# A change to a kernel

A Trainium2 kernel in Tile. Each change is traced through the code before it is run; then its result is given, and at the end why.

## The inputs

From the reference program:

~~~python
D_MODEL = 1024
BATCH = 1
SEQ = 2048
DEPTH = 1
W_RWKV = D_MODEL // 2
HD_RWKV = 64
H_RWKV = W_RWKV // HD_RWKV
LORA_DECAY = 32
LORA_ICLR = 32
LORA_GATE = 96
GN_EPS = 64e-5
W_GLA = D_MODEL - W_RWKV
DV_GLA = 128
H_GLA = W_GLA // DV_GLA
DK_GLA = DV_GLA // 2
LORA_GK = 16
GK_NORMALIZER = 16.0
GLA_CHUNK = 64
GLA_EPS = 1e-5
D_FF = ((8 * D_MODEL // 3 + 255) // 256) * 256
RMS_EPS = 1e-6
RWKV_SPLITS = (W_RWKV, W_RWKV, W_RWKV, LORA_DECAY, LORA_ICLR, LORA_GATE)
GLA_SPLITS = (H_GLA * DK_GLA, H_GLA * DK_GLA, W_GLA, W_GLA, LORA_GK)
D_RWKV_IN = sum(RWKV_SPLITS)
D_GLA_IN = sum(GLA_SPLITS)
D_IN = D_RWKV_IN + D_GLA_IN
kernel_name = "hymba_rwkv7_gla_swiglu"
_first_inputs = setup_inputs
_narrow_inputs = setup_inputs
~~~

The reference program's inputs, by name, type and shape:

~~~text
x: float32 [1, 2048, 1024]
rms1_g: float32 [1, 1024]
w_in: float32 [1, 1024, 3248]
mu_shift: float32 [1, 1696]
decay_base: float32 [1, 512]
decay_up: float32 [1, 32, 512]
iclr_base: float32 [1, 512]
iclr_up: float32 [1, 32, 512]
gate_up: float32 [1, 96, 512]
k_k: float32 [1, 512]
k_a: float32 [1, 512]
r_k: float32 [1, 8, 64]
lnx_w: float32 [1, 512]
lnx_b: float32 [1, 512]
gk_up: float32 [1, 16, 256]
gk_bias: float32 [1, 256]
gla_norm_g: float32 [1, 128]
w_out: float32 [1, 1024, 1024]
rms2_g: float32 [1, 1024]
ffn_gate: float32 [1, 1024, 2816]
ffn_up: float32 [1, 1024, 2816]
ffn_down: float32 [1, 2816, 1024]
final_g: float32 [1024]
~~~

## The kernel

This version passes the check below. Parts that the changes do not touch are left out, as marked.

~~~python
from contextlib import ExitStack
import heapq
import itertools
import math
import numpy as np
import concourse.bass as bass
import concourse.tile as tile
from concourse import mybir
F32 = mybir.dt.float32
F32R = mybir.dt.float32r
BF16 = mybir.dt.bfloat16
I32 = mybir.dt.int32
AF = mybir.ActivationFunctionType
ALU = mybir.AluOpType
PSUM = bass.MemoryType.PSUM
DRAM = bass.MemoryType.DRAM
D = 1024
KT = D // 128
D_FF = 2816
NF = D_FF // 128
BLK = 512
NCH = BLK // 64
NPR = BLK // 128
HP = 4
NZ = 26
CDEC = math.exp(-0.5)
RMS_EPS = 1e-6
GN_EPS = 64e-5
GLA_EPS = 1e-5
ZR, ZK, ZV, ZL, ZG, ZQ, ZKG, ZVG, ZOG = 0, 4, 8, 12, 13, 14, 16, 18, 22
V_MU, V_DB, V_IB, V_KK, V_KA, V_RK, V_LW, V_LB, V_GB, V_NG, V_G1 = 0, 14, 18, 22, 26, 30, 34, 38, 42, 44, 45
NV = 53
C_ID, C_MS, C_MI, C_CA, C_SEL, C_ONE, C_CEN, C_DEL = 0, 128, 192, 256, 384, 386, 514, 642
NC_ = 642 + 256
# ... lines 35 to 41 left out
    same = (p // 64)[:, None] == (p // 64)[None, :]
# ... lines 43 to 51 left out
class Order:
    HOP = 70.0
    AHEAD = 400.0
    def __init__(self, nc):
        self.nc = nc
        self.free = {}
        self.written, self.read = {}, {}
        self.old, self.tags = {}, {}
        self.done, self.locks = {}, {}
        self.at = 0
        self.f32r = self.ln = False
        self.live = {}
        self.n = 0
    def pool(self, p):
        return Slots(self, p)
    def cost(self, i):
# ... lines 68 to 151 left out
    def check(self):
        tags = {}
        for x, (tag, a, b, bufs) in self.live.items():
            if a is not None:
                tags.setdefault((tag, bufs), []).append((a, b, x))
        for (tag, bufs), l in tags.items():
            ev = sorted([(a, 1, x) for a, b, x in l] + [(b + 0.5, -1, x) for a, b, x in l])
            c, held = 0, []
            for _, d, x in ev:
                c += d
                held = held + [x] if d > 0 else [y for y in held if y != x]
                assert c <= bufs, (tag, bufs, held)
    def run(self, streams):
        q = [[0.0, n, name, gen, filler] for n, (name, gen, filler) in enumerate(streams)]
        waiting = {}
        while q:
# ... lines 168 to 183 left out
            elif isinstance(r, str):
# ... lines 185 to 187 left out
                else:
                    waiting.setdefault(r, []).append(s)
            elif r[0] == "set":
                t = max(s[0], end, pe if s[4] else 0.0)
# ... lines 192 to 196 left out
            elif r[0] == "lock":
                if self.locks.get(r[1]):
                    waiting.setdefault(("lock", r[1]), []).append(s)
                else:
                    self.locks[r[1]] = s[2]
# ... lines 202 to 215 left out
class Slots:
    def __init__(self, order, pool):
        self.order, self.pool = order, pool
    def tile(self, shape, dtype, name, tag=None, bufs=None):
        kw = {} if bufs is None else {"bufs": bufs}
        if tag is not None:
            kw["tag"] = tag
        t = self.pool.tile(shape, dtype, name=name, **kw)
        o = self.order
        key = (id(self.pool), tag or name)
        x = t.tensor.name
        l = o.tags.setdefault(key, [])
        if bufs:
            o.live[x] = [key[1], None, None, bufs]
            if len(l) >= bufs:
                p = l[-bufs]
                o.old[x] = lambda: max(o.written.get(p, (0.0,))[0], o.read.get(p, (0.0,))[0]) + o.HOP
        l.append(x)
        return t
class K:
    def __init__(self, tc, T, ins, out, mix_out=None):
        self.tc, self.nc, self.T, self.I, self.out = tc, tc.nc, T, ins, out
        self.mix_out = mix_out
    def build(self):
        tc, nc = self.tc, self.nc
        with ExitStack() as ctx:
            self.dram = ctx.enter_context(tc.tile_pool(name="dram", bufs=1, space=DRAM))
            self.mix = self.mix_out if self.mix_out is not None else \
                self.dram.tile([self.T // 128, 128, KT, 128], F32, name="mix")
            self.small = ctx.enter_context(tc.tile_pool(name="small", bufs=2))
            self.base = ctx.enter_context(tc.tile_pool(name="base", bufs=1))
            self.phase_a(ctx)
            self.phase_b()
    def rsqrt(self, x, n, name):
        y = self.small.tile([128, n], F32, name=name + "_y")
        t = self.small.tile([128, n], F32, name=name + "_t")
        self.newton(x, y, t)
        return y
    def newton(self, x, y, t):
        nc = self.nc
        nc.vector.tensor_scalar(out=y.bitcast(I32), in0=x.bitcast(I32), scalar1=-0.5, scalar2=float(0x5F3759DF),
                                op0=ALU.mult, op1=ALU.add)
        for _ in range(3):
            nc.vector.tensor_tensor(out=t, in0=y, in1=y, op=ALU.mult)
            nc.vector.scalar_tensor_tensor(out=t, in0=t, scalar=-0.5, in1=x, op0=ALU.mult, op1=ALU.mult)
            nc.vector.scalar_tensor_tensor(out=y, in0=t, scalar=1.5, in1=y, op0=ALU.add, op1=ALU.mult)
# ... lines 262 to 264 left out
    def row_rs(self, ss, keep=None):
        nc = self.nc
        x = self.small.tile([128, 1], F32, name="rn_x")
        nc.vector.tensor_tensor(out=x, in0=ss[:, 0:1], in1=ss[:, 1:2], op=ALU.add)
        nc.vector.tensor_scalar(out=x, in0=x, scalar1=1.0 / D, scalar2=RMS_EPS, op0=ALU.mult, op1=ALU.add)
        y = self.small.tile([128, 1], F32, name="rn_y") if keep is None else keep
        t = self.small.tile([128, 1], F32, name="rn_t")
# ... lines 272 to 277 left out
    def row_scale(self, x, junk, keep=None):
        nc = self.nc
        ss = self.small.tile([128, 2], F32, name="rn_ss")
        for i in range(2):
            nc.scalar.activation(out=junk, in_=x[:, i * 512:i * 512 + 512], func=AF.Square, accum_out=ss[:, i:i + 1])
        return self.row_rs(ss, keep)
    def phase_a(self, ctx):
        tc, nc, I = self.tc, self.nc, self.I
        self.ca = ca = ctx.enter_context(tc.tile_pool(name="ca", bufs=1))
        self.s = ctx.enter_context(tc.tile_pool(name="s", bufs=2))
        self.pp = ctx.enter_context(tc.tile_pool(name="pp", bufs=1, space=PSUM))
        self.hs = self.dram.tile([self.T, D], F32, name="hs")
        self.ssb = self.base.tile([128, self.T // 128, 2], F32, name="ssb")
        self.rsb = self.base.tile([128, self.T // 128], F32, name="rsb")
        self.g2 = self.base.tile([128, KT], F32, name="g2")
        self.n2, self.nb_, self.wf = {}, {}, []
        self.x0 = []
        for k in range(KT):
            x = self.s.tile([128, NPR, 128], F32, name="xk", **self.X0[k])
            nc.sync.dma_start(out=x, in_=self.xcols(0, k))
            self.x0.append(x)
        self.ident = self.base.tile([128, 128], F32, name="ident")
        nc.sync.dma_start(out=self.ident, in_=self.I["cst"][:, C_ID:C_ID + 128])
        nc.sync.dma_start(out=self.g2, in_=I["g2"])
        self.vec = vec = ca.tile([128, NV], F32, name="vec")
        nc.sync.dma_start(out=vec, in_=I["vec"])
        cst = ca.tile([128, C_ONE - 128 + 128], F32, name="cst")
        nc.sync.dma_start(out=cst[:, 0:C_ONE - 128], in_=I["cst"][:, 128:C_ONE])
        nc.sync.dma_start(out=cst[:, C_ONE - 128:], in_=I["cst"][:, C_CEN:C_CEN + 128])
        raw = self.s.tile([128, 128 + 256], F32, name="cst_raw", tag="ta", bufs=5)
# ... lines 308 to 312 left out
        self.dlt = ca.tile([128, 256], BF16, name="dlt")
        nc.scalar.copy(out=self.dlt, in_=raw[:, 128:])
        self.one = ca.tile([128, 128], F32R, name="one")
        nc.scalar.copy(out=self.one, in_=raw[:, 0:128])
        self.scn = ca.tile([128, NCH, 64], BF16, name="scn")
# ... lines 318 to 320 left out
        self.om = ca.tile([128, 14], F32, name="om")
        nc.vector.tensor_scalar(out=self.om, in0=vec[:, V_MU:V_MU + 14], scalar1=-1.0, scalar2=1.0,
                                op0=ALU.mult, op1=ALU.add)
        self.hv = ca.tile([128, NV], F32, name="hv")
        nc.vector.tensor_scalar(out=self.hv, in0=vec, scalar1=0.5, scalar2=None, op0=ALU.mult)
        self.oka = ca.tile([128, 4], F32, name="oka")
        nc.vector.tensor_scalar(out=self.oka, in0=self.hv[:, V_KA:V_KA + 4], scalar1=-1.0, scalar2=1.0,
                                op0=ALU.mult, op1=ALU.add)
        self.tu = ca.tile([128, 8, 64], F32, name="tu")
        nc.gpsimd.memset(self.tu, 0.0)
        self.cr = ca.tile([128, 14], F32, name="cr")
        nc.gpsimd.memset(self.cr, 0.0)
        self.S = []
        for hp in range(HP):
            pair = [ca.tile([128, 128], F32, name=f"S{hp}_{i}") for i in range(2)]
# ... lines 336 to 339 left out
        for j in range(2):
            t = ca.tile([128, 128], F32, name=f"SG{j}")
# ... lines 342 to 351 left out
    def stacks(self):
        nc = self.nc
        def stack(name, n, order):
            raw = self.s.tile([96, n], F32, name="wst_raw", tag="ta", bufs=5)
            for i in range(3):
                nc.sync.dma_start(out=raw[32 * i:32 * i + 32, :], in_=self.I[name])
            w = self.s.tile([96, n], F32R, name="w_" + name, bufs=1)
            nc.scalar.copy(out=w, in_=raw)
            lo = slice(32 * order, 32 * order + 32)
            nc.vector.tensor_tensor(out=w[lo, :], in0=raw[lo, :], in1=w[lo, :].bitcast(F32), op=ALU.subtract)
            return w
# ... lines 363 to 365 left out
        self.wg = self.ca.tile([96, 512], F32, name="wg")
        nc.sync.dma_start(out=self.wg, in_=self.I["gup"])
    SEQZ = [ZL, ZK, ZR, ZV, ZQ, ZKG, ZVG, ZK + 1, ZR + 1, ZV + 1, ZVG + 1, ZG, ZOG, ZK + 2, ZR + 2, ZV + 2, ZOG + 1,
            ZQ + 1, ZKG + 1, ZK + 3, ZR + 3, ZV + 3, ZVG + 2, ZVG + 3, ZOG + 2, ZOG + 3]
    SEQL = [ZL, ZK, ZR, ZV, ZQ, ZKG, ZVG, ZK + 1, ZR + 1, ZV + 1, ZVG + 1, ZK + 2, ZR + 2, ZV + 2, ZG, ZOG,
            ZK + 3, ZR + 3, ZV + 3, ZOG + 1, ZQ + 1, ZKG + 1, ZVG + 2, ZVG + 3, ZOG + 2, ZOG + 3]
    def streams(self):
        nb = self.T // BLK
        def each(f, m):
            for b in range(nb):
                for i in range(m):
                    yield from f(b, i)
        return [("b", each(self.stage_b, HP), False), ("a2", each(self.stage_a2, HP), False),
                ("e", self.evac(nb), False), ("w", self.weights(nb), False), ("x", self.rows(nb), False), ("p", self.prep_a(nb, 0), False), ("p", self.prep_a(nb, 1), False),
                ("a", each(self.stage_a, HP), False), ("g", each(self.gmix, 2), False),
                ("ow", self.out_w(nb), False), ("om", self.out_m(nb), False), ("oe", self.out_e(nb), False), ("fw", self.ffn_w(nb), False), ("np", self.prep_l(nb), False), ("nt", self.prep_t(nb), False),
                ("z", itertools.chain(self.zmm(nb), self.out_mm(nb)), True)]
    X0 = [dict(tag="xb", bufs=4)] * 4 + [dict(tag="gq", bufs=1), dict(tag="gkk", bufs=1)] + [dict(tag="gso", bufs=2)] * 2
    def xcols(self, b, k):
        xb = self.I["x"][b * BLK:(b + 1) * BLK, :].rearrange("(j p) d -> p j d", p=128)
        return xb[:, :, k * 128:(k + 1) * 128]
    def pt(self, tag, name, shape, bufs=1):
        return self.pp.tile(shape, F32, name=name, tag=tag, bufs=bufs)
    def zd(self, name, shape, i):
        return self.pt(f"zd{i % 2}", name, shape)
    def ma(self, name, shape):
        return self.pt("ma", name, shape, 2)
    def mb(self, name, shape):
        return self.pt("mb", name, shape)
    def mg(self, name, shape):
        return self.pt("mg", name, shape)
    def tz(self, name):
        return self.s.tile([128, BLK], F32, name=name, tag="tz", bufs=3)
    def ta(self, name):
        return self.s.tile([128, BLK], F32, name=name, tag="ta", bufs=5)
    def tb(self, name):
        return self.s.tile([128, BLK], F32, name=name, tag="tb", bufs=2)
    def tg(self, name):
        return self.s.tile([128, BLK], F32, name=name, tag="tg", bufs=2)
    def rms(self, ss):
        nc = self.nc
        s1 = self.small.tile([128, NPR], F32, name="ss1")
        nc.vector.tensor_reduce(out=s1, in_=ss, op=ALU.add, axis=mybir.AxisListType.X)
        nc.vector.tensor_scalar(out=s1, in0=s1, scalar1=1.0 / D, scalar2=RMS_EPS, op0=ALU.mult, op1=ALU.add)
        return self.rsqrt(s1, NPR, "rn0")
    def nstat0(self):
        nc = self.nc
        ss = self.small.tile([128, NPR, KT], F32, name="ss0", bufs=1)
# ... lines 414 to 423 left out
    def nstat(self, b):
        nc = self.nc
        ss = self.small.tile([128, NPR, 2], F32, name="ss", bufs=1)
        for j in range(NPR):
            for i in range(2):
                x = self.s.tile([128, 512], F32, name="x", tag="xb", bufs=4)
                r0 = b * BLK + j * 128
                nc.sync.dma_start(out=x, in_=self.I["x"][r0:r0 + 128, 512 * i:512 * i + 512])
                yield
                nc.scalar.activation(out=x, in_=x, func=AF.Square, accum_out=ss[:, j, i:i + 1])
                yield
        return self.rms(ss)
    def rows(self, nb):
        nc = self.nc
        self.xs, self.nhl = {}, {}
        for b in range(nb):
            if b:
                yield f"pt{b - 1}.{KT - 1}"
                yield f"pt{b - 1}.{KT - 2}"
                rs = yield from self.nstat(b)
            else:
                rs = self.nstat0()
                yield
            x = self.x0 if not b else []
            def load(k):
                t = self.s.tile([128, NPR, 128], F32, name="xk", tag="xb", bufs=4)
                nc.sync.dma_start(out=t, in_=self.xcols(b, k))
                x.append(t)
            if b:
                for k in range(4):
                    load(k)
                yield
            for k in range(KT):
                if k % 2:
                    for j in range(NPR):
                        nc.scalar.activation(out=x[k][:, j, :], in_=x[k][:, j, :], func=AF.Copy, scale=rs[:, j:j + 1])
                else:
                    nc.vector.tensor_tensor(out=x[k], in0=x[k], in1=rs.unsqueeze(2).to_broadcast([128, NPR, 128]),
                                            op=ALU.mult)
                self.xs[b, k] = x[k]
                yield ("set", f"xs{b}.{k}")
                if b and 2 < k < KT - 1:
                    yield f"pt{b}.{k - 3}"
                    load(k + 1)
                    yield
                if not b and k == 3:
                    self.stacks()
                    yield
    def prep_a(self, nb, odd):
        nc = self.nc
        for b in range(nb):
            for k in range(odd, KT, 2):
                yield f"xs{b}.{k}"
                x = self.xs.pop((b, k))
                if not odd:
                    if b:
                        yield f"zk{b - 1}.{k // 2}"
                    self.nhl[b, k] = [self.s.tile([128, 2, BLK], F32R, name=n, bufs=4) for n in ("nh", "nl")]
# ... lines 482 to 503 left out
    def weights(self, nb):
# ... lines 505 to 507 left out
        for b in range(nb):
            for i, ct in enumerate(self.SEQL if b == nb - 1 else self.SEQZ):
                src = self.I["win"][ct].rearrange("p (k c) -> p k c", k=KT)
                raws = []
                for h in range(2):
                    raw = self.s.tile([128, 4, 128], F32, name="w_raw", bufs=2)
# ... lines 514 to 519 left out
                whi = self.s.tile([128, KT, 128], F32R, name="w_hi", bufs=2)
                wlo = self.s.tile([128, KT, 128], F32R, name="w_lo", bufs=2)
# ... lines 522 to 573 left out
    def shift(self, ps, i, rows=128):
        nc = self.nc
        sh = self.s.tile([128, BLK + 1], F32, name="sh", bufs=1)
        nc.gpsimd.tensor_copy(out=sh[0:rows, 0:1], in_=self.cr[0:rows, i:i + 1])
        nc.scalar.activation(out=sh[0:rows, 1:], in_=ps[0:rows], func=AF.Copy,
                             scale=self.vec[0:rows, V_MU + i:V_MU + i + 1])
        yield
        nc.gpsimd.tensor_copy(out=self.cr[0:rows, i:i + 1], in_=sh[0:rows, BLK:BLK + 1])
        return sh
    def shifted(self, ps, i, o, rows=128):
        sh = yield from self.shift(ps, i, rows)
        self.nc.vector.scalar_tensor_tensor(out=o[0:rows], in0=ps[0:rows], scalar=self.om[0:rows, i:i + 1],
                                            in1=sh[0:rows, 0:BLK], op0=ALU.mult, op1=ALU.add)
    def lora_l(self, b, ps, used):
# ... lines 588 to 596 left out
        dw, da, dg = [self.s.tile([96, BLK], F32R, name=n, bufs=1) for n in ("dw", "da", "dg")]
        self.lo["dw", b], self.lo["da", b], self.lo["dg", b] = dw, da, dg
        for src, dst, same, lo in ((th[0:32], dw, 0, 2), (t1[32:64], da, 1, 2), (t1[64:96], dg, 2, 1)):
# ... lines 600 to 606 left out
    def lora_g(self, b, ps, used):
        nc = self.nc
        t2 = self.tz("lor")
        yield from self.shifted(ps, 13, t2, rows=96)
        yield used
        if b:
            yield f"b{b * HP - 1}"
        sg = self.lo["sg", b] = self.s.tile([96, BLK], F32, name="sg", bufs=1)
        nc.scalar.activation(out=sg, in_=t2[0:96], func=AF.Tanh, scale=0.5)
        yield
        nc.vector.tensor_scalar(out=sg, in0=sg, scalar1=0.5, scalar2=0.5, op0=ALU.mult, op1=ALU.add)
        yield ("set", f"g{b}")
    def rkv_z(self, b, ct, ps, used):
# ... lines 620 to 622 left out
        if ct == ZK + hp:
            if n > 1:
                yield f"a{n - 2}"
            o = self.s.tile([128, BLK], F32, name="k", bufs=2)
# ... lines 627 to 629 left out
        elif ct == ZR + hp:
            o = self.rkv[n][0] = self.s.tile([128, BLK], F32, name="r", bufs=2)
            yield from self.shifted(ps, hp, o)
            yield used
        else:
            sh = yield from self.shift(ps, 8 + hp)
            v = self.rkv[n][2] = self.s.tile([128, NPR, 2, 64], F32, name="v", bufs=2)
# ... lines 637 to 645 left out
    def decay_g(self, b, j):
# ... lines 647 to 669 left out
        pc = self.small.tile([128, NCH], F32, name="gpc", bufs=2)
        nc.gpsimd.tensor_copy(out=pc.unsqueeze(2), in_=c3(eb)[:, :, 63:64])
        self.dec = pc, eb, m
    def gla_z(self, b, ct, ps, used):
        nc, s = self.nc, self.s
        i = b * 2 + (ct - ZQ if ct < ZKG else ct - ZKG if ct < ZVG else (ct - ZVG) // 2 if ct < ZOG else (ct - ZOG) // 2)
        if ct < ZKG:
            if i:
                yield f"gm{i - 1}"
            q = s.tile([128, BLK], F32, name="gq", bufs=1)
# ... lines 680 to 682 left out
        elif ct < ZVG:
            k = s.tile([128, BLK], F32, name="gkk", bufs=1)
# ... lines 685 to 687 left out
        elif ct < ZOG:
            h = (ct - ZVG) % 2
            if not h:
                self.V = s.tile([128, 2, NPR, 128], F32, name="gV", bufs=1)
            V = self.V
# ... lines 693 to 705 left out
        else:
# ... lines 707 to 709 left out
            so = s.tile([128, BLK], F32, name="gso", bufs=2)
# ... lines 711 to 716 left out
    WRAW = [[("w_raw", 2)] * 2 + [("w_dup", 1), ("w_iup", 1), ("dw", 1), ("da", 1), ("k", 2), ("r", 2)],
            [("w_raw", 2)] * 2 + [("gq", 1), ("gkk", 1)] + [("gso", 2)] * 2 + [("tg", 2)] * 2]
    def jobs(self, nb):
        n, m = (nb - 1) * NPR, nb * NPR
        return [(t, 0, 0) for t in range(n)] + [(t, 1, 1) for t in range(m)] + [(t, 0, 2) for t in range(n, m)]
    def out_w(self, nb):
# ... lines 723 to 725 left out
        for x in range(3):
            raws = []
            for k in range(KT):
# ... lines 729 to 733 left out
                raw = self.s.tile([128, 512], F32, name="wo_raw", tag=tag, bufs=bufs)
# ... lines 735 to 740 left out
            def sub(k):
                h, l = self.wo[x, k]
                eng = nc.vector if k % 2 else nc.gpsimd
                eng.tensor_tensor(out=l, in0=raws[k], in1=h.bitcast(F32), op=ALU.subtract)
            for k in range(KT):
                if not k % 2:
                    if x < 2:
                        yield f"ok{k // 2}" if x else f"zk{b}.{k // 2}"
                        pair = [self.s.tile([128, 2, BLK], F32R, name="wo", tag=t, bufs=4) for t in ("nh", "nl")]
                    else:
                        pair = [self.bt("W2", "wo", [128, 2, BLK], F32R) for _ in range(1 if k == KT - 2 else 2)]
                        if k == KT - 2:
                            pair.append([self.s.tile([128, BLK], F32R, name="wo", tag="k", bufs=2) for _ in range(2)])
# ... lines 754 to 762 left out
    def out_m(self, nb):
# ... lines 764 to 767 left out
        for n, (t, _, _) in enumerate(self.jobs(nb)):
# ... lines 769 to 772 left out
            for i in range(2):
                raw = self.s.tile([128, 4, 128], F32, name="mraw", tag="xb", bufs=4)
# ... lines 775 to 780 left out
            mh, ml = [self.s.tile([128, KT, 128], F32R, name=m, tag=g, bufs=2) for m, g in (("mh", "w_hi"), ("ml", "w_lo"))]
# ... lines 782 to 807 left out
    def out_e(self, nb):
        nc = self.nc
        yield "evac"
        junk = self.s.tile([128, BLK], F32, name="osq", tag="dg", bufs=1)
        for n, (t, d, x) in enumerate(self.jobs(nb)):
            r = slice(t * 128, t * 128 + 128)
            c = slice(d * 512, d * 512 + 512)
            h = self.s.tile([128, 512], F32, name="hx", tag="tz", bufs=3)
# ... lines 816 to 826 left out
    def rscale(self, b):
        nc = self.nc
        bs = slice(b * NPR, b * NPR + NPR)
        s1, s2 = self.ssb[:, bs, 0], self.ssb[:, bs, 1]
        nc.vector.tensor_tensor(out=s1, in0=s1, in1=s2, op=ALU.add)
        nc.vector.tensor_scalar(out=s1, in0=s1, scalar1=1.0 / D, scalar2=RMS_EPS, op0=ALU.mult, op1=ALU.add)
        self.newton(s1, self.rsb[:, bs], s2)
# ... lines 834 to 874 left out
    def ffn_w(self, nb):
# ... lines 876 to 881 left out
        g = self.s.tile([128, D], F32, name="raw", tag="bk", bufs=1)
# ... lines 883 to 887 left out
        for i in range(2):
            yield from self.wsplit(g[:, i * 512:i * 512 + 512], "wg", nc.vector)
    def xload(self, half, k, i, n):
        r0 = half * 1024 + n * 512
        hb = self.hs[r0:r0 + 512, :].rearrange("(j p) d -> p j d", p=128)
        x = self.bt("xr", "hk", [128, 4, 128])
        kk = k + 4 * i
        self.nc.sync.dma_start(out=x, in_=hb[:, :, kk * 128:(kk + 1) * 128])
        return x
    def xturn(self, half, k, i, n, x, psum, cls):
        nc = self.nc
        b = half * 2 + n
# ... lines 900 to 920 left out
    def xsums(self, k):
        nc = self.nc
        X = {(i, n): self.X.pop((k, i, n)) for i in range(2) for n in range(2)}
        for c, o, a, b in (("T1", (0, 0), (0, 1), (0, 0)), ("T3", (0, 1), (1, 1), (0, 1)),
                           ("T2", (1, 1), (1, 1), (0, 0)), ("T4", (1, 0), (1, 0), (1, 1))):
            nc.gpsimd.tensor_tensor(out=X[o], in0=X[a], in1=X[b], op=ALU.subtract)
            yield None, None
            yield c, X[o]
    def xsplit(self, c, k, src):
        nc = self.nc
        if k < 2:
            h, l = [self.bt("n2", "n2", [128, 512], F32R) for _ in range(2)]
        else:
            hl = self.bt("n4", "n2", [128, 2, 512], F32R)
            h, l = hl[:, 0], hl[:, 1]
        nc.scalar.copy(out=h, in_=src)
        yield
        nc.vector.tensor_tensor(out=l, in0=src, in1=h.bitcast(F32), op=ALU.subtract)
        self.n2[c, k] = h, l
        yield
    def wsplit(self, src, name, eng):
        nc = self.nc
        hl = self.bt("W", name, [128, 2, 512], F32R)
        nc.scalar.copy(out=hl[:, 0], in_=src)
        yield
        eng.tensor_tensor(out=hl[:, 1], in0=src, in1=hl[:, 0].bitcast(F32), op=ALU.subtract)
        self.wf.append(hl)
        yield
    def stage_a(self, b, hp):
# ... lines 950 to 956 left out
        hs = slice(hp * 128, (hp + 1) * 128)
        Pm = s.tile([128, NCH, 65], F32, name="Pm", bufs=3)
        nc.gpsimd.memset(Pm[:, :, 0:1], 1.0)
        c3 = lambda ap: ap.rearrange("p (c t) -> p c t", t=64)
        p4 = lambda ap: ap.rearrange("p (a x t) -> p a x t", x=2, t=64)
        u = self.ma("u", [128, BLK])
        nc.tensor.matmul(out=u, lhsT=self.wd_s[:, hs], rhs=self.lo["dw", b], start=True, stop=True)
        u2 = self.ma("u", [128, BLK])
        nc.tensor.matmul(out=u2, lhsT=self.wa_s[:, hs], rhs=self.lo["da", b], start=True, stop=True)
# ... lines 966 to 985 left out
        rin = self.small.tile([128, NPR, 2], F32, name="rin")
# ... lines 987 to 1006 left out
        bk = s.tile([128, NPR, 4, 64], F32, name="bk", bufs=1)
# ... lines 1008 to 1011 left out
        art = s.tile([128, 4 * NPR + 1, 64], F32, name="ar", bufs=2)
# ... lines 1013 to 1020 left out
        uv = [s.tile([128, 2, 2, 128], F32, name="uv", bufs=4) for _ in range(2)]
# ... lines 1022 to 1031 left out
        e = s.tile([128, 2, NPR, 2, 64], F32, name="e", bufs=1)
        br = [s.tile([128, 4, 4, 64], F32, name="br", bufs=4) for _ in range(2)]
# ... lines 1034 to 1063 left out
        prh = self.s.tile([128, BLK], F32R, name="prh", tag="ta", bufs=5)
        prl = self.s.tile([128, BLK], F32R, name="prl", tag="ta", bufs=5)
        nc.scalar.copy(out=prh, in_=pr)
# ... lines 1067 to 1074 left out
        bv = s.tile([128, BLK], F32, name="bv", bufs=2)
# ... lines 1076 to 1080 left out
    def stage_a2(self, b, hp):
# ... lines 1082 to 1086 left out
        ed = s.tile([128, 32, 8], F32, name="ed", tag="lt", bufs=1)
# ... lines 1088 to 1092 left out
        ln = s.tile([128, 32, 32], F32, name="ln", bufs=1)
        nc.vector.transpose(out=ln, in_=ed.unsqueeze(2).to_broadcast([128, 32, 4, 8]))
        R = s.tile([128, NPR, 2, 2, 64], F32, name="R", bufs=2)
# ... lines 1096 to 1100 left out
        nc.scalar.copy(out=R[:, :, 0].rearrange("p a h d -> p a (h d)"), in_=atp)
        lm = s.tile([128, 32, 8], F32, name="lm", bufs=1)
        nc.gpsimd.tensor_copy(out=lm, in_=self.dlt.rearrange("p (k i) -> p k i", i=8))
        lt = s.tile([128, 32, 8], F32, name="lt", bufs=1)
# ... lines 1105 to 1121 left out
        ui = s.tile([128, 8, 32], F32, name="ui", tag="lt", bufs=1)
        nc.vector.transpose(out=ui.rearrange("p a (i x) -> p i x a", x=4), in_=lm.rearrange("p k i -> p i k"))
        W = s.tile([128, 8, 32], F32, name="W", tag="lm", bufs=1)
        nc.vector.transpose(out=W.rearrange("p a k -> p (a k)"), in_=ui.rearrange("p a k -> p (a k)"))
        yield 1500.0
        up = lambda par: slice(64 * par, 64 * par + 32)
        lw = lambda par: slice(64 * par + 32, 64 * par + 64)
        tu = self.tu
        ps = self.mb("zt", [128, 2, 8, 32])
# ... lines 1131 to 1150 left out
        X = R
# ... lines 1152 to 1166 left out
        ar = art[:, :4 * NPR].rearrange("p (a x) t -> p a x t", x=4)
        nc.scalar.copy(out=ar[:, :, 0:4:3, :], in_=wtp.rearrange("p a (x t) -> p a x t", x=2))
        self.ab[n_] = (Pm, ar, uv, X)
        yield ("set", f"x{n_}")
    def stage_b(self, b, hp):
# ... lines 1172 to 1175 left out
        Pm, ar, uv, X = self.ab.pop(n)
        br, bv = self.bb.pop(n)
        col = lambda base: self.vec[:, base + hp:base + hp + 1]
        hs = slice(hp * 128, (hp + 1) * 128)
        S = self.S[hp]
        y = self.tb("y").rearrange("p (a v) -> p a v", v=128)
        for c in range(NCH):
# ... lines 1183 to 1191 left out
            st = s.tile([128, 128], F32, name="st", bufs=1)
            nc.scalar.activation(out=st, in_=so, func=AF.Copy, scale=Pm[:, c, 64:65])
            yield
            nc.vector.tensor_tensor(out=uvc[q], in0=yp[q, c % 4], in1=X[q, j, 1].rearrange("p h v -> p (h v)"),
                                    op=ALU.add)
            yield
            for h in range(2):
                nc.tensor.matmul(out=ch[:, c % 4, h, :],
                                 lhsT=br[c // 4][:, c % 4, 2 * h:2 * h + 2, :].rearrange("p x t -> p (x t)"),
# ... lines 1201 to 1214 left out
                for x in range(2):
                    r = slice(64 - 64 * x, 128 - 64 * x)
                    nc.vector.tensor_tensor(out=yj[r], in0=yp[r, x:4:2, :], in1=yj[r], op=ALU.add)
            yield
        yield ("set", f"bc{n}")
        sq = self.pt("yp", "ysq", [128, BLK])
        nc.scalar.activation(out=sq, in_=y.rearrange("p a v -> p (a v)"), func=AF.Square)
        yield
        va = self.small.tile([128, 2 * NPR], F32, name="va")
# ... lines 1224 to 1237 left out
        gp = self.pt("ch", "gp", [128, BLK])
        nc.tensor.matmul(out=gp, lhsT=self.wg[:, hs], rhs=self.lo["sg", b], start=True, stop=True)
        yield
        nc.vector.scalar_tensor_tensor(out=bv, in0=ytp, scalar=col(V_LW), in1=bv, op0=ALU.mult, op1=ALU.add)
        m = yn
        p4 = lambda ap: ap.rearrange("p (a x t) -> p a x t", x=2, t=64)
        for par in range(2):
            nc.vector.scalar_tensor_tensor(out=p4(m)[:, :, par, :], in0=p4(bv)[:, :, 1 - par, :], scalar=col(V_LB),
                                           in1=p4(gp)[:, :, par, :], op0=ALU.add, op1=ALU.mult)
        yield
        self.store_mix(b, hp, m)
        yield ("set", f"b{n}")
    def store_mix(self, b, k, m):
        t0 = b * NPR
        self.nc.sync.dma_start(out=self.mix[t0:t0 + NPR, :, k, :].rearrange("j p c -> p j c"),
                               in_=m.rearrange("p (j c) -> p j c", c=128))
    def gmix(self, b, jj):
# ... lines 1255 to 1258 left out
        SG = self.SG[jj]
# ... lines 1260 to 1265 left out
        nc.scalar.copy(out=kt, in_=kp)
        yield ("unlock", "mg")
        yield
        SS = s.tile([128, NCH, 128], F32, name="gss", bufs=1)
# ... lines 1270 to 1272 left out
        for par in range(2):
# ... lines 1274 to 1281 left out
            if not par:
# ... lines 1283 to 1285 left out
                ps = d
            dps.append(ps)
        for c in range(NCH):
            st = s.tile([128, 128], F32, name="gst", bufs=1)
# ... lines 1290 to 1296 left out
        for h in range(2):
# ... lines 1298 to 1321 left out
            va = self.small.tile([128, NPR], F32, name="gva")
# ... lines 1323 to 1344 left out
    SEQ = {
# ... lines 1346 to 1349 left out
        "n2": [("Pm", 3)] * 3 + [("r", 2)] * 2 + [("v", 2)] * 2 + [("ta", 5)] * 5 + [("uv", 4)] * 4 + [("tb", 2)] * 2
              + [("bv", 2)] * 2 + [("gq", 1), ("gkk", 1)] + [("gso", 2)] * 2 + [("tg", 2)] * 2
              + [("sh", 1), ("sg", 1)],
        "xr": [("w_raw", 2)],
        "xf": [("dw", 1), ("da", 1), ("w_dup", 1), ("w_iup", 1)],
        "xg": [("gV", 1), ("ln", 1)],
        "S": [("xb", 4)],
        "C": [("tz", 3)] * 3 + [("dg", 1)] + [("k", 2)] * 2,
        "P8": [("ma", 2), ("mb", 1), ("mg", 1), ("zd0", 1), ("ma", 2), ("zd1", 1), ("ch", 1), ("yp", 1)],
        "h": [("xb", 4)] * 4 + [("tz", 3)] * 3 + [("dg", 1)],
        "sq": [("k", 2)],
        "xl": [("k", 2)],
        "hr": [("nh", 4)] * 4 + [("nl", 4)] * 4,
        "R12": [("e", 1), ("gss", 1)] + [("ar", 2)] * 2 + [("R", 2)] * 2 + [("gV", 1), ("ln", 1)] + [("w_hi", 2)] * 2
               + [("w_lo", 2)] * 2,
    }
    def bt(self, cls, name, shape, dtype=F32):
        seq = self.SEQ[cls]
        i = self.nb_[cls] = self.nb_.get(cls, -1) + 1
        tag, bufs = seq[i % len(seq)]
        return (self.pp if cls == "P8" else self.s).tile(shape, dtype, name=name, tag=tag, bufs=bufs)
    def phase_b(self):
        nc, I, T = self.nc, self.I, self.T
        self.hid = {(h, n): self.dram.tile([NF, 128, 512], F32, name=f"hid{h}_{n}")
                    for h in range(T // 1024) for n in range(2)}
        self.xd = self.dram.tile([KT // 2, 7, 128, 512], F32, name="xd")
        self.gbf, self.norms = None, []
        self.td = self.dram.tile([NF // 4, 4, 128, 2, 512], F32, name="td")
        for half in range(T // 1024):
            more = (half + 1) * 1024 < T
            self.up(half, more)
            self.load = iter([(k, i) for k in range(KT // 2) for i in range(7)]) if more else iter([])
            if more:
                for n in range(2):
                    self.down(half, n)
            else:
                self.down_s(half)
            for _ in self.load:
                raise AssertionError
    XN = ["X11", "X21", "X22", "T1", "T3", "T2", "T4"]
    def up(self, half, more):
        nc, I = self.nc, self.I
        for f in range(NF):
# ... lines 1393 to 1398 left out
            g1, g2, u1, u2 = [t[:, i * 512:i * 512 + 512] for t in (g, u) for i in range(2)]
            def split(src, name, eng=nc.vector):
                for _ in self.wsplit(src, name, eng):
                    pass
            if not self.first:
                split(g1, "wg")
                split(g2, "wg")
            self.first = []
            S = []
            def comb(a, b, op):
                t = self.bt("S", "S", [128, 512])
                nc.gpsimd.tensor_tensor(out=t, in0=a, in1=b, op=op)
                return t
            s1 = comb(u1, u2, ALU.add)
            s2 = comb(s1, g1, ALU.subtract)
            s3 = comb(g1, u1, ALU.subtract)
            s4 = comb(g2, s2, ALU.subtract)
            def prod(x):
                w = self.wf.pop(0)
                ps = self.bt("P8", "up", [128, 512])
                for k in range(KT // 2):
                    ks = slice(k * 128, (k + 1) * 128)
                    h, l = self.n2[x, k]
                    nc.tensor.matmul(out=ps, lhsT=w[:, 0, ks], rhs=h, start=(k == 0), stop=False)
                    nc.tensor.matmul(out=ps, lhsT=w[:, 0, ks], rhs=l, start=False, stop=False)
                    nc.tensor.matmul(out=ps, lhsT=w[:, 1, ks], rhs=h, start=False, stop=(k == KT // 2 - 1))
                return ps
            ct = lambda: self.bt("C", "C", [128, 512])
            def add(o, ps, b, op=ALU.add):
                nc.vector.tensor_tensor(out=o, in0=ps, in1=b, op=op)
# ... lines 1429 to 1431 left out
            nc.scalar.activation(out=b, in_=b, func=AF.Silu)
            split(s2, "ws", nc.gpsimd)
            add(a, prod("T2"), a)
            split(s3, "ws", nc.gpsimd)
            c = ct()
            add(c, prod("T3"), a)
            split(s1, "ws", nc.gpsimd)
            p5 = prod("T1")
            add(a, p5, a)
            d = ct()
            add(d, p5, c)
            split(s4, "ws", nc.gpsimd)
            add(a, prod("X22"), a)
# ... lines 1445 to 1469 left out
    def down(self, half, n):
        nc, I = self.nc, self.I
        r0 = half * 1024 + n * 512
        if self.gbf is None:
            self.gbf = self.s.tile([128, D], F32, name="gbf", tag="bk", bufs=1)
            nc.sync.dma_start(out=self.gbf, in_=I["gf"].partition_broadcast(128))
        P = [self.bt("P8", "dn", [128, 512]) for _ in range(8)]
        for f in range(NF):
# ... lines 1478 to 1495 left out
            for t in range(4):
                ts = slice(t * 128, t * 128 + 128)
                for d in range(2):
                    ds = slice(d * 512, d * 512 + 512)
                    ps = P[2 * t + d]
                    nc.tensor.matmul(out=ps, lhsT=hh[:, ts], rhs=wh[:, ds], start=(f == 0), stop=False)
                    nc.tensor.matmul(out=ps, lhsT=hh[:, ts], rhs=wl[:, ds], start=False, stop=False)
                    nc.tensor.matmul(out=ps, lhsT=hl[:, ts], rhs=wh[:, ds], start=False, stop=(f == NF - 1))
            if f > 1:
                for _ in range(1):
# ... lines 1506 to 1522 left out
    def down_s(self, half):
        nc, I = self.nc, self.I
        r0 = half * 1024
        NG = NF // 4
        hid = [[self.hid[half, n][:, :, :][0:NG * 4].rearrange("(g a b) p c -> g b p a c", a=2, b=2)[:, b]
                for b in range(2)] for n in range(2)]
        wd = I["wd"][0:NG * 512, :].rearrange("(g a b p) c -> g b p a c", a=2, b=2, p=128)
        acc = [[self.bt("n2", "acc", [128, 512]) for _ in range(7)] for _ in range(4)]
        rows = lambda n, t: slice(r0 + n * 512 + t * 128, r0 + n * 512 + t * 128 + 128)
        def split(src, cls, eng):
            h, l = [self.bt(cls, "sp", [128, 2, 512], F32R) for _ in range(2)]
            nc.scalar.copy(out=h, in_=src)
            eng.tensor_tensor(out=l, in0=src, in1=h.bitcast(F32), op=ALU.subtract)
            return [(h[:, a], l[:, a]) for a in range(2)]
        pool = nc.gpsimd.tensor_tensor
        for g in range(NG):
            def load(n, b):
                t = self.bt("hr", "hr", [128, 2, 512])
                nc.sync.dma_start(out=t, in_=hid[n][b][g])
                return t
            def weight(b, d, eng):
                raw = self.bt("raw", "raw", [128, 2, 512])
                src = self.td[g, d] if b is None else wd[g, b][:, :, d * 512:d * 512 + 512]
                nc.sync.dma_start(out=raw, in_=src)
                return split(raw, "R12", eng)
            if not g:
                a11 = [self.bt("xr", "hr", [128, 512]) for _ in range(2)]
                x = []
                for a in range(2):
                    nc.sync.dma_start(out=a11[a], in_=hid[0][0][g][:, a])
                    h, l = [self.bt("xf", "hh", [128, 512], F32R) for _ in range(2)]
                    nc.scalar.copy(out=h, in_=a11[a])
                    nc.vector.tensor_tensor(out=l, in0=a11[a], in1=h.bitcast(F32), op=ALU.subtract)
                    x.append((h, l))
            else:
                t11 = load(0, 0)
                a11 = [t11[:, a] for a in range(2)]
                x = split(t11, "R12", nc.vector)
            a12, a21, a22 = load(0, 1), load(1, 0), load(1, 1)
            s1, s2 = [self.bt("hr", "hs", [128, 2, 512]) for _ in range(2)]
            def product(i, x, w):
                for t in range(4):
                    ts = slice(t * 128, t * 128 + 128)
                    ps = self.bt("P8", "dn", [128, 512])
                    for a in range(2):
                        (hh, hl), (wh, wl) = x[a], w[a]
                        nc.tensor.matmul(out=ps, lhsT=hh[:, ts], rhs=wh, start=(a == 0), stop=False)
                        nc.tensor.matmul(out=ps, lhsT=hh[:, ts], rhs=wl, start=False, stop=False)
                        nc.tensor.matmul(out=ps, lhsT=hl[:, ts], rhs=wh, start=False, stop=(a == 1))
                    o = acc[t][i]
                    if g:
                        nc.vector.tensor_tensor(out=o, in0=ps, in1=o, op=ALU.add)
                    elif i in self.RES:
                        n, d = self.RES[i]
                        nc.sync.dma_start(out=o, in_=self.hs[rows(n, t), d * 512:d * 512 + 512])
                        nc.vector.tensor_tensor(out=o, in0=ps, in1=o, op=ALU.add)
                    else:
                        nc.scalar.copy(out=o, in_=ps)
            pool(out=s1, in0=a21, in1=a22, op=ALU.add)
            product(0, x, weight(0, 0, nc.vector))
            for a in range(2):
                pool(out=s2[:, a], in0=s1[:, a], in1=a11[a], op=ALU.subtract)
            product(1, split(a12, "R12", nc.vector), weight(1, 0, nc.vector))
            product(2, split(s2, "R12", nc.vector), weight(None, 1, nc.gpsimd))
            for a in range(2):
                pool(out=a21[:, a], in0=a11[a], in1=a21[:, a], op=ALU.subtract)
            product(3, split(a21, "R12", nc.vector), weight(None, 2, nc.gpsimd))
            product(4, split(s1, "R12", nc.vector), weight(None, 0, nc.gpsimd))
            pool(out=a12, in0=a12, in1=s2, op=ALU.subtract)
            product(5, split(a12, "R12", nc.vector), weight(1, 1, nc.gpsimd))
            product(6, split(a22, "R12", nc.vector), weight(None, 3, nc.gpsimd))
        xs, ws = [], []
        for n in range(2):
            t = self.bt("hr", "hr", [128, 2, 512])
            nc.sync.dma_start(out=t, in_=self.hid[half, n][NG * 4:NF].rearrange("a p c -> p a c"))
            xs.append(split(t, "R12", nc.vector))
        for a in range(2):
            raw = self.bt("raw", "raw", [128, D])
            f = NG * 4 + a
            nc.sync.dma_start(out=raw, in_=I["wd"][f * 128:(f + 1) * 128, :])
            h, l = [self.bt("R12", "wd", [128, D], F32R) for _ in range(2)]
            nc.scalar.copy(out=h, in_=raw)
            nc.vector.tensor_tensor(out=l, in0=raw, in1=h.bitcast(F32), op=ALU.subtract)
            ws.append((h, l))
        for t in range(4):
            p1, p2, p6, p7, p5, p3, p4 = acc[t]
            r = self.bt("h", "h", [128, 512])
            nc.sync.dma_start(out=r, in_=self.hs[rows(1, t), 512:1024])
            pool(out=r, in0=r, in1=p5, op=ALU.add)
            def add(eng, o, a, b):
                eng.tensor_tensor(out=o, in0=a, in1=b, op=ALU.add)
            add(nc.vector, p2, p1, p2)
            add(nc.vector, p6, p1, p6)
            add(nc.vector, p7, p6, p7)
            add(nc.vector, p5, p6, p5)
            add(nc.gpsimd, p3, p5, p3)
            add(nc.vector, p4, p7, p4)
            add(nc.gpsimd, r, p7, r)
            C = [[p2, p3], [p4, r]]
            ss = self.small.tile([128, 2, 2], F32, name="dn_ss")
            y = self.small.tile([128, 2], F32, name="dn_y")
            for n in range(2):
                ts = slice(t * 128, t * 128 + 128)
                for d in range(2):
                    ds = slice(d * 512, d * 512 + 512)
                    ps = self.bt("P8", "dn", [128, 512])
                    for a in range(2):
                        (hh, hl), (wh, wl) = xs[n][a], ws[a]
                        nc.tensor.matmul(out=ps, lhsT=hh[:, ts], rhs=wh[:, ds], start=(a == 0), stop=False)
                        nc.tensor.matmul(out=ps, lhsT=hh[:, ts], rhs=wl[:, ds], start=False, stop=False)
                        nc.tensor.matmul(out=ps, lhsT=hl[:, ts], rhs=wh[:, ds], start=False, stop=(a == 1))
                    c = C[n][d]
# ... lines 1635 to 1641 left out
            for n in range(2):
                for d in range(2):
                    ds = slice(d * 512, d * 512 + 512)
                    c = C[n][d]
                    nc.vector.scalar_tensor_tensor(out=c, in0=c, scalar=y[:, n:n + 1], in1=self.gbf[:, ds],
                                                   op0=ALU.mult, op1=ALU.mult)
                    nc.sync.dma_start(out=self.out[rows(n, t), ds], in_=c)
    RES = {1: (0, 0), 5: (0, 1), 6: (1, 0)}
    def last_norm(self, r0, P, last):
        nc = self.nc
        rt = slice(r0, r0 + 128)
        H = [self.bt("h", "h", [128, 512]) for _ in range(2)]
        for d in range(2):
            ds = slice(d * 512, d * 512 + 512)
            if last or not d:
                nc.sync.dma_start(out=H[d], in_=self.hs[rt, ds])
                nc.vector.tensor_tensor(out=H[d], in0=P[d], in1=H[d], op=ALU.add)
            else:
                nc.scalar.copy(out=H[d], in_=P[d])
        def norm():
            ss = self.small.tile([128, 2], F32, name="rn_ss")
            for d in range(2):
                if d and not last:
                    x = self.bt("sq", "hx", [128, 512])
                    nc.sync.dma_start(out=x, in_=self.hs[rt, 512:1024])
                    nc.gpsimd.tensor_tensor(out=H[d], in0=H[d], in1=x, op=ALU.add)
                nc.scalar.activation(out=self.bt("sq", "sq", [128, 512]), in_=H[d], func=AF.Square,
# ... lines 1669 to 1677 left out
        else:
            self.norms.append(norm)
def layout(inp):
    a = {k: np.asarray(v) for k, v in inp.items()}
    x = a["x"][0]
    w = a["w_in"][0]
    tiles = []
    def cols(*rng):
        t = np.zeros((D, 128), np.float32)
        o = 0
        for lo, n in rng:
            t[:, o:o + n] = w[:, lo:lo + n]
            o += n
        tiles.append(t)
    for i in range(12):
        cols((i * 128, 128))
# ... lines 1694 to 1719 left out
def kernel(x, rms1_g, w_in, mu_shift, decay_base, decay_up, iclr_base, iclr_up, gate_up, k_k, k_a, r_k,
# ... lines 1721 to 1729 left out
    ins = {n: nc.dram_tensor("in_" + n, v.shape, mybir.dt.from_np(v.dtype), kind="ExternalInput").ap()
           for n, v in arrays.items()}
    T = arrays["x"].shape[0]
    out = nc.dram_tensor("out_0", (T, D), F32, kind="ExternalOutput").ap()
# ... lines 1734 to 1738 left out
~~~

## The check

Each version is built for the chip and then run in the instruction-level simulator with its race detector on. The run must end, and the outputs must be finite and agree with the reference within bounds. A version can fail by a data race, a semaphore race, a deadlock, NaN or inf, wrong values, a read of memory that it has not written, or a refusal by the build. The simulator fills memory that was never written with NaN and refuses most reads of bytes that still belong to an earlier tile. Tile gives a tile its slot at its first write; tiles of one tag take their slots in the order in which the code first writes them, while other ready work may be reordered; a deadlock over slots is found when the kernel is built.

## Change 1, to the kernel above

~~~diff
--- before.py
+++ after.py
@@ -1194,7 +1194,7 @@
             yield
             nc.vector.tensor_tensor(out=uvc[q], in0=yp[q, c % 4], in1=X[q, j, 1].rearrange("p h v -> p (h v)"),
                                     op=ALU.add)
-            yield
+            yield 600.0
             for h in range(2):
                 nc.tensor.matmul(out=ch[:, c % 4, h, :],
                                  lhsT=br[c // 4][:, c % 4, 2 * h:2 * h + 2, :].rearrange("p x t -> p (x t)"),
@@ -1215,7 +1215,7 @@
                 for x in range(2):
                     r = slice(64 - 64 * x, 128 - 64 * x)
                     nc.vector.tensor_tensor(out=yj[r], in0=yp[r, x:4:2, :], in1=yj[r], op=ALU.add)
-            yield
+            yield 600.0
         yield ("set", f"bc{n}")
         sq = self.pt("yp", "ysq", [128, BLK])
         nc.scalar.activation(out=sq, in_=y.rearrange("p a v -> p (a v)"), func=AF.Square)
@@ -1359,6 +1359,7 @@
         "h": [("xb", 4)] * 4 + [("tz", 3)] * 3 + [("dg", 1)],
         "sq": [("k", 2)],
         "xl": [("k", 2)],
+        "x8": [("dw", 1), ("da", 1), ("w_dup", 1), ("w_iup", 1)] + [("xb", 4)] * 4,
         "hr": [("nh", 4)] * 4 + [("nl", 4)] * 4,
         "R12": [("e", 1), ("gss", 1)] + [("ar", 2)] * 2 + [("R", 2)] * 2 + [("gV", 1), ("ln", 1)] + [("w_hi", 2)] * 2
                + [("w_lo", 2)] * 2,
@@ -1578,47 +1579,60 @@
                         nc.vector.tensor_tensor(out=o, in0=ps, in1=o, op=ALU.add)
                     else:
                         nc.scalar.copy(out=o, in_=ps)
+                    if g == NG - 1:
+                        p1, p2, p6, p7, p5, p3, p4 = acc[t]
+                        add = lambda eng, o, a: eng.tensor_tensor(out=o, in0=o, in1=a, op=ALU.add)
+                        if i == 1:
+                            add(nc.gpsimd, p2, p1)
+                        elif i == 2:
+                            add(nc.gpsimd, p6, p1)
+                        elif i == 3:
+                            add(nc.gpsimd, p7, p6)
+                        elif i == 4:
+                            nc.sync.dma_start(out=p1, in_=self.hs[rows(1, t), 512:1024])
+                            add(nc.gpsimd, p1, p5)
+                            add(nc.vector, p5, p6)
+                            add(nc.gpsimd, p1, p7)
+                        elif i == 5:
+                            add(nc.gpsimd, p3, p5)
+                        elif i == 6:
+                            add(nc.vector, p4, p7)
             pool(out=s1, in0=a21, in1=a22, op=ALU.add)
             product(0, x, weight(0, 0, nc.vector))
             for a in range(2):
                 pool(out=s2[:, a], in0=s1[:, a], in1=a11[a], op=ALU.subtract)
             product(1, split(a12, "R12", nc.vector), weight(1, 0, nc.vector))
             product(2, split(s2, "R12", nc.vector), weight(None, 1, nc.gpsimd))
+            if g == NG - 1:
+                xs, ws = [], []
+                for n in range(2):
+                    xs.append([])
+                    for a in range(2):
+                        t = self.bt("xr", "hr", [128, 512])
+                        nc.sync.dma_start(out=t, in_=self.hid[half, n][NG * 4 + a])
+                        h, l = [self.bt("x8", "hh", [128, 512], F32R) for _ in range(2)]
+                        nc.scalar.copy(out=h, in_=t)
+                        nc.vector.tensor_tensor(out=l, in0=t, in1=h.bitcast(F32), op=ALU.subtract)
+                        xs[n].append((h, l))
             for a in range(2):
                 pool(out=a21[:, a], in0=a11[a], in1=a21[:, a], op=ALU.subtract)
-            product(3, split(a21, "R12", nc.vector), weight(None, 2, nc.gpsimd))
+            product(3, split(a21, "R12", nc.vector), weight(None, 2, nc.vector if g == NG - 1 else nc.gpsimd))
             product(4, split(s1, "R12", nc.vector), weight(None, 0, nc.gpsimd))
             pool(out=a12, in0=a12, in1=s2, op=ALU.subtract)
             product(5, split(a12, "R12", nc.vector), weight(1, 1, nc.gpsimd))
+            if g == NG - 1:
+                for a in range(2):
+                    raw = self.bt("raw", "raw", [128, D])
+                    f = NG * 4 + a
+                    nc.sync.dma_start(out=raw, in_=I["wd"][f * 128:(f + 1) * 128, :])
+                    h, l = [self.bt("hr", "wd", [128, D], F32R) for _ in range(2)]
+                    nc.scalar.copy(out=h, in_=raw)
+                    nc.vector.tensor_tensor(out=l, in0=raw, in1=h.bitcast(F32), op=ALU.subtract)
+                    ws.append((h, l))
             product(6, split(a22, "R12", nc.vector), weight(None, 3, nc.gpsimd))
-        xs, ws = [], []
-        for n in range(2):
-            t = self.bt("hr", "hr", [128, 2, 512])
-            nc.sync.dma_start(out=t, in_=self.hid[half, n][NG * 4:NF].rearrange("a p c -> p a c"))
-            xs.append(split(t, "R12", nc.vector))
-        for a in range(2):
-            raw = self.bt("raw", "raw", [128, D])
-            f = NG * 4 + a
-            nc.sync.dma_start(out=raw, in_=I["wd"][f * 128:(f + 1) * 128, :])
-            h, l = [self.bt("R12", "wd", [128, D], F32R) for _ in range(2)]
-            nc.scalar.copy(out=h, in_=raw)
-            nc.vector.tensor_tensor(out=l, in0=raw, in1=h.bitcast(F32), op=ALU.subtract)
-            ws.append((h, l))
         for t in range(4):
             p1, p2, p6, p7, p5, p3, p4 = acc[t]
-            r = self.bt("h", "h", [128, 512])
-            nc.sync.dma_start(out=r, in_=self.hs[rows(1, t), 512:1024])
-            pool(out=r, in0=r, in1=p5, op=ALU.add)
-            def add(eng, o, a, b):
-                eng.tensor_tensor(out=o, in0=a, in1=b, op=ALU.add)
-            add(nc.vector, p2, p1, p2)
-            add(nc.vector, p6, p1, p6)
-            add(nc.vector, p7, p6, p7)
-            add(nc.vector, p5, p6, p5)
-            add(nc.gpsimd, p3, p5, p3)
-            add(nc.vector, p4, p7, p4)
-            add(nc.gpsimd, r, p7, r)
-            C = [[p2, p3], [p4, r]]
+            C = [[p2, p3], [p4, p1]]
             ss = self.small.tile([128, 2, 2], F32, name="dn_ss")
             y = self.small.tile([128, 2], F32, name="dn_y")
             for n in range(2):
~~~

### Trace

1. The diff, in order.
 - `stage_b`: two bare `yield`s become `yield 600.0`, one after the `uvc[q]` add and one at the end of the chunk loop. No tile changes.
 - `SEQ`: new class `"x8"` = dw, da, w_dup, w_iup, then xb four times, with the same `bufs` as elsewhere.
 - `product`: for `g == NG - 1`, combinations of `acc[t]` are issued after products 1 to 6, and `hs` is loaded into `p1`.
 - The `xs` build moves between products 2 and 3, using classes `xr` and `x8`.
 - `weight(None, 2, ...)` uses vector for its subtraction in the last group.
 - The `ws` build moves between products 5 and 6, using classes `raw` and `hr`.
 - The tail loses `r`, class `h`, the combinations and the local `add`. `C` becomes `[[p2, p3], [p4, p1]]`.

2. Is a float a legal yield in `stage_b`? `stage_a2` already does `yield 1500.0`, and it is driven by the same `run`. The branch of `run` that handles numbers is left out. Both places yielded before, so other streams could already be placed there; only the moment of resumption moves. Within the stream, the order of `st`, `ch`, `yp` and `uv` accesses stays the same. What can change is the relative order of streams on shared tags. Printed guards such as `yield f"a{n - 2}"` before `k`, `gm{i - 1}` before `gq`, and locks such as "mg" do not depend on time. The guards of several other tags lie in omitted lines, so a residual risk of a slot cycle remains here.

3. Are the combinations algebraically the same? `acc[t]` indices 0..6 are p1, p2, p6, p7, p5, p3, p4, and product i writes index i. NG = 22 // 4 = 5, so this runs at g = 4, where the `if g:` branch has already added `ps` into `o`.
 - i = 1: p2 += p1. Old: p2 = p1 + p2.
 - i = 2: p6 += p1, with p1 still the product.
 - i = 3: p7 += p6, with p6 already combined, as in the old order.
 - i = 4: p1 is overwritten by `hs[rows(1, t), 512:1024]`, then p1 += p5 (raw p5), then p5 += p6, then p1 += p7.
 - i = 5: p3 += p5 (combined). i = 6: p4 += p7 (combined).
 The old `r` was hs + raw p5 + combined p7, the same sum in the same order. The values agree.

4. Is p1 overwritten too early? Its readers are the i = 1 and i = 2 adds, both earlier in the code for the same t. The DMA write of p1 is an ordinary tile access, so its write-after-read waits are generated. The p5 add into p1 precedes `add(nc.vector, p5, p6)`, a cross-engine write-after-read on p5 that is tracked the same way. `RES` loads happened at g = 0 for indices 1, 5 and 6 and are not repeated. This closes.

5. Operands on gpsimd: p1..p7 come from `bt("n2", ...)`, which goes through `self.s`, SBUF. The PSUM tile `ps` is read only by vector or scalar. The Trainium skill's PSUM page denies GpSimd any PSUM access, and no new gpsimd operand is in PSUM. All operands start at partition 0, so no vector operation has two inputs in different quadrants.

6. `xs`: for n = 0, 1 and a = 0, 1, `self.hid[half, n][20 + a]` is [128, 512] from a [22, 128, 512] tensor; 20 and 21 are in bounds. The old slice `[20:22]` gave the same planes. `xs[n]` holds two (h, l) pairs, and the tail's `hh[:, ts]` indexes [128, 512] correctly. The rounded F32R pair is made by scalar copy and vector subtract, as elsewhere.

7. `x8` slots: eight tiles are asked for: dw, da; w_dup, w_iup; xb, xb; xb, xb. Each is 512 x 4 = 2048 bytes. dw and da are [96, BLK] F32R, also 2 KiB, and `xf` already puts [128, 512] in all four singles. xb tiles are 2 KiB. There is no growth. Previous holders: the g = 0 `xf` tiles were last read by product 0 of group 0; xb was held by `S` and `h` tiles of earlier phases. All eight stay live through the last t of the tail. Does anything later ask for those tags? The printed tail no longer calls `bt("h", ...)`. `sq` uses tag k. The tail's lines 1635 to 1641 are left out and cannot be checked for a class holding xb or dg, nor for a use of the removed local `add`.

8. `xr` slots: tag w_raw with 2 buffers, four tiles in turn at g = 4. The third needs the first released; that one is read only by its copy and its subtract, both issued before. The two a11 tiles of group 0 were last read at `a21 = a11 - a21` in group 0. No cycle.

9. `ws` in `hr`: does it collide with the still needed a22? Let B be the `hr` index of t11 in group 4. Then a12 = B+1, a21 = B+2, a22 = B+3, s1 = B+4, s2 = B+5, and `ws` takes B+6..B+9. Four nh and four nl alternate with period 8, so a slot is sure to be free for each once the tiles of its tag up to the one 8 back are released: B-2 and B-1 (group 3's s1, s2), B (t11), B+1 (a12). The last reads of t11 are its split, the s2 subtract and the a21 subtract, all before product 3. The last read of a12 is `split(a12, ...)` of product 5, just before the `ws` block. a22 at B+3 would be needed only by an eleventh tile. The numbers fit whatever the start index. With group 0 taking 5 and groups 1 to 3 taking 6 each, B = 23 if the count starts at zero. Size: [128, 1024] F32R is 4096 bytes, equal to the [128, 2, 512] slots.

10. `raw` order: two raws come before `weight(None, 3)` instead of after. The class list is left out, but each raw is read only by its copy and subtract, issued right behind, so insertion cannot hold a slot across a later request. `R12` loses eight tail requests, which only loosens its twelve slots.

11. Names: `xs, ws` are set at g = 4 before both fills and before the tail. `product` unpacks p1..p4 locally. The new block assigns t, n, a, h, l, raw and f, none read afterwards by `product`, which has its own t, a and n. `x` and `a11` are untouched, and `a11` is still valid for the following subtract.

12. PSUM: the sequence of `P8` requests is unchanged: 28 per group, then the tail's. Each group still starts with `start=(a == 0)` and ends with its stop. The combinations touch only SBUF, so no bank is shared anew.

13. Weighing. No printed fault was found. The riskiest new access is the fourth `ws` tile, which asks for a slot of the tag that holds a12; it closes because `product(5, split(a12, "R12", nc.vector), ...)` stands before it. The p1 reload closes because both readers of p1 come earlier. What remains is a slot deadlock from the retimed streams and the unseen tail lines. The forecast is a pass.

Verdict before the run: it passes the check (chance of passing: 86 in 100).

### Result

The version passed the check. It also gave the right result on a Trainium2 chip.

## Why change 1 passed

A near version deadlocked:

~~~text
DeadlockException: Deadlock detected!
Tile sp_24571 (needed by I-24573, InstTensorCopy from kernel.py::1535) is waiting for a slot of tag 'ar' of pool 's' (bufs=2); all of that tag's slots are held by wd_24454, wd_24455.
Tile sp_24577 (needed by I-24579, InstTensorCopy from kernel.py::1535) is waiting for a slot of tag 'R' of pool 's' (bufs=2); all of that tag's slots are held by wd_24460, wd_24461.
Tile dn_24861 (needed by I-24862, InstMatmult from kernel.py::1644) is waiting for a slot of tag 'zd1' of pool 'pp' (bufs=1); all of that tag's slots are held by dn_24737.
If the tiles on a line above must be live at the same time, raise bufs= for their tag or give some of them another tag.
[cut]
~~~

From that version to this one:

~~~diff
--- before.py
+++ after.py
@@ -1615,12 +1615,4 @@
                         nc.vector.tensor_tensor(out=l, in0=t, in1=h.bitcast(F32), op=ALU.subtract)
                         xs[n].append((h, l))
-                for a in range(2):
-                    raw = self.bt("raw", "raw", [128, D])
-                    f = NG * 4 + a
-                    nc.sync.dma_start(out=raw, in_=I["wd"][f * 128:(f + 1) * 128, :])
-                    h, l = [self.bt("R12", "wd", [128, D], F32R) for _ in range(2)]
-                    nc.scalar.copy(out=h, in_=raw)
-                    nc.vector.tensor_tensor(out=l, in0=raw, in1=h.bitcast(F32), op=ALU.subtract)
-                    ws.append((h, l))
             for a in range(2):
                 pool(out=a21[:, a], in0=a11[a], in1=a21[:, a], op=ALU.subtract)
@@ -1629,4 +1621,13 @@
             pool(out=a12, in0=a12, in1=s2, op=ALU.subtract)
             product(5, split(a12, "R12", nc.vector), weight(1, 1, nc.gpsimd))
+            if g == NG - 1:
+                for a in range(2):
+                    raw = self.bt("raw", "raw", [128, D])
+                    f = NG * 4 + a
+                    nc.sync.dma_start(out=raw, in_=I["wd"][f * 128:(f + 1) * 128, :])
+                    h, l = [self.bt("hr", "wd", [128, D], F32R) for _ in range(2)]
+                    nc.scalar.copy(out=h, in_=raw)
+                    nc.vector.tensor_tensor(out=l, in0=raw, in1=h.bitcast(F32), op=ALU.subtract)
+                    ws.append((h, l))
             product(6, split(a22, "R12", nc.vector), weight(None, 3, nc.gpsimd))
         for t in range(4):
~~~

The easiest place to break is the storage for the four long-lived `wd` tiles, which are last read in the tail. A tag slot is reused only after its holder's last read. The code's request order and the message show this.

The near version took them with `self.bt("R12", "wd", ...)` before product 3. `R12` has 12 slots. Counted from zero, 122 requests come first, so the tiles land on both `ar` and both `R` slots, the tags the message names under `wd_24454`, `wd_24455`, `wd_24460` and `wd_24461`. Products 3 and 4 take eight more. Product 5's `split(a12, "R12", nc.vector)` then wants `ar` and its weight wants `R`. The `wd` readers stand after product 6, and the last of them cannot run while product 5 is stuck, so the wait never ends. The `zd1` line belongs to the same stall: its waiting matmul, at line 1644, is one of those tail readers. The `zd1` slot it wants is probably held by an earlier tail tile whose addition to `C` needs the result of product 5 (inferred, since the lines after `c = C[n][d]` are left out).

This version uses `self.bt("hr", "wd", ...)` after `product(5, split(a12, "R12", nc.vector), ...)`. For a slot to be free for each tile, it is enough that the tiles of its tag up to the one eight back are released: the previous group's `s1` and `s2`, then `t11` and `a12`, whose last reads all stand earlier. No later `hr` request is printed. `hr` at the earlier position would meet `t11` and `a12` still to be read (not run).

The trace in hindsight. Step 9 decided it: it ran the `hr` slots by hand and found every old holder already read. One slip there: "a22 at B+3 would be needed only by an eleventh tile". Counted eight back, it goes with B+11, the twelfth tile counting `t11` as first; the eleventh goes with `a21`. The conclusion stands, since `ws` ends at B+9. Step 10 counted `R12` correctly (eight requests removed, twelve slots) but did not say that long-lived tiles there would deadlock if the later splits and weights bring the list round to them before their last read. Steps 2, 7 and 10 rested partly on left-out lines: the rest of `run` and the stream guards, the tail, and the `raw` class. The passing run settles the doubts about retimed streams and about a tail use of the removed `add` for this build.

To carry over. When loads for a tail are moved up into a loop that draws from a rotating list of tags, count the requests that follow before the tiles' last read, and check both that the list does not come round to them and that the slots they take have had their last reads earlier in the code.
